# A change to a kernel

A Trainium2 kernel in Tile. Each change is traced through the code before it is run; then its result is given, and at the end why.

## The inputs

From the reference program:

~~~python
D_MODEL = 1024
BATCH = 1
SEQ = 512
DEPTH = 2
CHUNK = 64
Q_BLOCK = 128
N_MIXERS = 2
ATTN_HEADS = 8
ATTN_HEAD_DIM = 64
ATTN_WIDTH = ATTN_HEADS * 2 * ATTN_HEAD_DIM
ROPE_DIM = ATTN_HEAD_DIM // 4
ROPE_THETA = 500000.0
CONV_WIDTH = 3
CONV_CH = D_MODEL
D_FF = -(-8 * D_MODEL // (3 * 256)) * 256
ALPHA = (2 * DEPTH) ** 0.25
BETA = (8 * DEPTH) ** -0.25
N_ATTN_LAYERS = (DEPTH + 1) // 2
N_CONV_LAYERS = DEPTH // 2
LN_EPS = 1e-5
NEG_INF = -1e30
DEPTH_2 = 1
N_HEADS_ATTN = 8
N_KV_HEADS = 2
HEAD_DIM_ATTN = 64
ATTN_GROUP = N_HEADS_ATTN // N_KV_HEADS
WINDOW = 128
ATTN_BLOCK = WINDOW
N_REL_BUCKETS = 32
REL_MAX_DISTANCE = 128
N_HEADS_MLSTM = 4
HEAD_DIM_MLSTM = 128
MLSTM_CHUNK = 64
CONV_WIDTH_2 = 5
ATTN_Q_W = N_HEADS_ATTN * HEAD_DIM_ATTN
ATTN_KV_W = N_KV_HEADS * HEAD_DIM_ATTN
MLSTM_W = N_HEADS_MLSTM * HEAD_DIM_MLSTM
MLSTM_GATE_W = 2 * 2 * N_HEADS_MLSTM
MERGE_W = 2 * D_MODEL
D_IN_PROJ = sum(IN_SPLITS)
N_GROUPS = 4
EXPERTS_PER_GROUP = 8
TOP_K_EXPERT = 2
def setup_inputs(seed=0):
    out = dict(first_inputs(seed))
    for name, value in second_inputs(seed + 1).items():
        if name != "x":
            out[name + "_2"] = value
    return out
def setup_inputs(seed=0):
    import zlib
    import numpy as np
    out = dict(_drawn_inputs(seed))
    spreads = {}
    factors = {'attn_lambda_q2': 5.712,
     'attn_subln_g': 2.909,
     'norm1_g_2': 3.376,
     'attn_q_gain_2': 6.664,
     'attn_k_gain_2': 7.375,
     'attn_sink_2': 8.0,
     'mlstm_conv_b_2': 18.733,
     'mlstm_out_gain_2': 4.933,
     'merge_b_2': 7.072,
     'norm2_g_2': 2.704,
     'b_router_group_2': 3.343,
     'b_router_expert_2': 3.149}
    for name, (base, spread) in spreads.items():
        noise = np.random.default_rng([zlib.crc32(name.encode()), seed]).standard_normal(out[name].shape)
        drawn = base * np.exp(spread * noise) if base else spread * noise
        out[name] = __import__('jax').numpy.asarray(drawn.astype(out[name].dtype))
    for name, factor in factors.items():
        out[name] = (out[name] * factor).astype(out[name].dtype)
    return out
~~~

## The kernel

This version passes the check below. Parts that the changes do not touch are left out, as marked.

~~~python
import math
from contextlib import ExitStack
from itertools import chain, islice
import concourse.bass as bass
import concourse.tile as tile
from concourse import mybir
from concourse._compat import with_exitstack
F32 = mybir.dt.float32
F32R = mybir.dt.float32r
BF16 = mybir.dt.bfloat16
I32 = mybir.dt.int32
U32 = mybir.dt.uint32
# ... lines 13 to 18 left out
P = 128
T = 512
NT = T // P
D = 1024
KD = D // P
# ... lines 24 to 28 left out
NEG = -1e30
# ... lines 30 to 33 left out
def blocks_kernel(ctx: ExitStack, tc: tile.TileContext, a, out):
# ... lines 35 to 45 left out
    ring = dense.enter_context(tc.tile_pool(name="ring", bufs=2))
    def pbank(tag, name="pb"):
        return psum.tile([P, T], F32, tag=tag, name=name)
    def split(hi, lo, src):
        act.activation(hi, src, AF.Copy)
        dve.tensor_tensor(out=lo, in0=src, in1=hi.bitcast(F32), op=ALU.subtract)
    class Weights:
        def __init__(self):
            self.plan, self.raw, self.parts, self.n = [], {}, {}, 0
        def add(self, src, kt, cols, gain=None):
            self.plan.append((src, kt, cols, gain))
        def load(self, i):
            if i < len(self.plan) and i not in self.raw:
                src, kt, cols, gain = self.plan[i]
                raw = ring.tile([P, kt, cols], F32, tag="raw", name="raw")
                if callable(src):
                    src(raw)
                else:
                    for k0, k1 in ((0, kt // 2), (kt // 2, kt)) if i == 0 else ((0, kt),):
                        nc.sync.dma_start(raw[:, k0:k1], src[k0 * P:k1 * P].rearrange("(k p) c -> p k c", p=P))
                if gain is not None:
                    nc.gpsimd.tensor_tensor(out=raw, in0=raw, in1=gain().unsqueeze(2).to_broadcast([P, kt, cols]),
                                            op=ALU.mult)
                self.raw[i] = raw
        def prepare(self, i):
            if i < len(self.plan) and i not in self.parts:
                self.load(i)
                src, kt, cols, _ = self.plan[i]
                hi = ring.tile([P, kt, cols], F32R, tag="whi", name="whi")
                lo = ring.tile([P, kt, cols], F32R, tag="wlo", name="wlo")
                hk = (kt + 1) // 2
                for k0, k1 in ((0, hk), (hk, kt))[:kt]:
                    split(hi[:, k0:k1], lo[:, k0:k1], self.raw[i][:, k0:k1])
                self.parts[i] = (hi, lo)
        def get(self):
            i = self.n
            self.n += 1
            self.prepare(i)
            self.load(i + 1)
            self.prepare(i + 1)
            self.load(i + 2)
            return self.parts.pop(i)
    W = Weights()
    def weave(*streams):
        live = [[0, n, g] for g, n in streams]
        while live:
            e = min(live, key=lambda e: e[0] / e[1])
            e[0] += 1
            if next(e[2], live) is live:
                live.remove(e)
    def run(gen):
        for _ in gen:
            pass
    def mm3(ps, ah, al, bh, bl, start, stop):
        pe.matmul(ps, al, bh, start=start, stop=False)
        pe.matmul(ps, ah, bl, start=False, stop=False)
        pe.matmul(ps, ah, bh, start=False, stop=stop)
    def rsqrt(dst, src, n, eps, scale=1.0):
        h = small.tile([P, n], F32, tag="rs_v", name="rs_v")
        dve.tensor_scalar(out=h, in0=src, scalar1=0.5 * scale, scalar2=0.5 * eps, op0=ALU.mult, op1=ALU.add)
        newton(dst, h, n)
    def newton(dst, h, n):
# ... lines 108 to 112 left out
        for _ in range(3):
# ... lines 114 to 129 left out
    def to_T_half(xt, src, t, g):
        ps = psum.tile([P, 4, P], F32, tag="m", name="tp")
        for j in range(4):
            pe.transpose(ps[:, j, :], src[:, j * P:(j + 1) * P], ident)
        split(xt[0][:, 4 * g:4 * g + 4, t * P:(t + 1) * P],
              xt[1][:, 4 * g:4 * g + 4, t * P:(t + 1) * P], ps)
    def to_T(xt, src, t):
        for g in range(2):
            to_T_half(xt, src[:, g * 512:(g + 1) * 512], t, g)
    VEC = {}
    vecs = const.tile([P, P], F32, tag="vecs", name="vecs")
    def load_vectors(pool):
# ... lines 142 to 154 left out
        act.activation(vecs, vps, AF.Copy)
# ... lines 156 to 160 left out
    def make_bias(pool):
# ... lines 162 to 166 left out
        ps = pbank("m", "bps")
        pe.matmul(ps[0:8], tab, oh, start=True, stop=True)
        sb = pool.tile([8, T], F32, tag="pr1", name="sb")
        act.activation(sb, ps[0:8], AF.Copy)
        nc.gpsimd.dma_start(bias_dram, sb)
    class Norm:
# ... lines 173 to 183 left out
        def tile(self, t):
            x, s = X[:, t, :], self.sums[:, t]
            nm = small.tile([P, 2], F32, tag="lnm", name="lnm")
            for i, c in enumerate((HALF_MEAN, 1.0)):
                dve.tensor_scalar(out=nm[:, i:i + 1], in0=s[:, 0:1], scalar1=s[:, 1:2], scalar2=-c / D,
                                  op0=ALU.add, op1=ALU.mult)
            ss = small.tile([P, 2], F32, tag="nss", name="nss")
            for hh in range(2):
                act.activation(self.scr, x[:, hh * 512:(hh + 1) * 512], AF.Square, scale=HALF_MEAN,
                               bias=nm[:, 0:1], accum_out=ss[:, hh:hh + 1])
            dve.scalar_tensor_tensor(out=x, in0=x, scalar=nm[:, 1:2], in1=self.g, op0=ALU.add, op1=ALU.mult)
            rs = rms_scale(ss, LN_EPS)
            dve.scalar_tensor_tensor(out=x, in0=x, scalar=rs, in1=self.b, op0=ALU.mult, op1=ALU.add)
    HALF_MEAN = (0.5 / D) ** 0.5
    def rms_half(t, hh, ss, scr):
        act.activation(scr, X[:, t, hh * 512:(hh + 1) * 512], AF.Square, scale=HALF_MEAN,
# ... lines 200 to 210 left out
    def plan_out(w, nk, first=None):
        for half, pp in enumerate(out_parts(nk)):
            for k0, kt in (first if half == 0 and first else pp):
                W.add(w[k0 * P:(k0 + kt) * P, half * 512:(half + 1) * 512], kt, 512)
    def out_half0(kh, kl, nk, fin, first=None):
        banks = [None] * NT
        seen = 0
        for k0, kt in first or out_parts(nk)[0]:
            wh, wl = W.get()
            for t in range(NT):
                if banks[t] is None:
                    banks[t] = pbank("g", "po")
                for k in range(kt):
                    mm3(banks[t], kh[:, k0 + k, t * P:(t + 1) * P], kl[:, k0 + k, t * P:(t + 1) * P],
                        wh[:, k, :], wl[:, k, :], seen + k == 0, seen + k == nk - 1)
                if seen + kt == nk:
                    fin(t, 0, banks[t])
                yield
            seen += kt
    def out_half1(kh, kl, nk, fin, done):
        pp = out_parts(nk)[1]
        banks = [None] * NT
        seen = 0
        for k0, kt in pp[:-2]:
            wh, wl = W.get()
            for t in range(NT):
                if banks[t] is None:
                    banks[t] = pbank("g", "po")
                for k in range(kt):
                    mm3(banks[t], kh[:, k0 + k, t * P:(t + 1) * P], kl[:, k0 + k, t * P:(t + 1) * P],
                        wh[:, k, :], wl[:, k, :], seen + k == 0, False)
                yield
            seen += kt
        ws = [(k0, kt) + W.get() for k0, kt in pp[-2:]]
        for t in range(NT):
            if banks[t] is None:
                banks[t] = pbank("g", "po")
            s = seen
            for k0, kt, wh, wl in ws:
                for k in range(kt):
                    mm3(banks[t], kh[:, k0 + k, t * P:(t + 1) * P], kl[:, k0 + k, t * P:(t + 1) * P],
                        wh[:, k, :], wl[:, k, :], s == 0, s == nk - 1)
                    s += 1
# ... lines 254 to 259 stand in the diff
            for evac, (wh, wl) in zip(evacs, ws):
                ps = psum.tile([P, 256], F32, tag="g", name="pq")
                for k in range(KD):
                    mm3(ps, xt[0][:, k, t * P:(t + 1) * P], xt[1][:, k, t * P:(t + 1) * P],
                        wh[:, k, :], wl[:, k, :], k == 0, k == KD - 1)
                evac(t, ps)
                yield
# ... lines 267 to 284 stand in the diff
        load_xt(t)
    with tc.tile_pool(name="att", bufs=2, side="right", reuse_waits="tile") as ap_, \
            tc.tile_pool(name="att1", bufs=1, side="right", reuse_waits="tile") as a1:
        V = a1.tile([P, NT, D], F32, tag="V", name="V")
        oT = (a1.tile([P, KD, T], F32R, tag="oh", name="oh"), a1.tile([P, KD, T], F32R, tag="ol", name="ol"))
        plan_out(a["attn_w_o"][0], KD, WO_FIRST)
        def rotary(x):
            v = x.rearrange("p t (c e) -> p t c e", e=64)
            x1, x2 = v[:, :, :, 0:8], v[:, :, :, 8:16]
            cc = rope[:, 0].unsqueeze(2).to_broadcast([P, NT, 4, 8])
            ss = rope[:, 1].unsqueeze(2).to_broadcast([P, NT, 4, 8])
            tmp = ap_.tile([P, 4, NT * 4, 8], F32, tag="pr1", name="rt")
            tmp = [tmp[:, i].rearrange("p (t c) e -> p t c e", c=4) for i in range(4)]
            for o, i0, i1 in ((0, x1, cc), (1, x2, ss), (2, x2, cc), (3, x1, ss)):
                dve.tensor_tensor(out=tmp[o], in0=i0, in1=i1, op=ALU.mult)
# ... lines 300 to 313 stand in the diff
                pe.transpose(ps[:, t * P:(t + 1) * P], qk[n, h // 2][:, t, h % 2 * P:(h % 2 + 1) * P], ident)
            return ps
        def head_start(h):
            kT = ap_.tile([P, 2, T], F32R, tag="kT", name="kT")
            qT = ap_.tile([P, 2, 2, T], F32R, tag="qT", name="qT")
            up, down = slice(0, 64), slice(64, P)
            ps = head_turned("k", h)
            for c, rows in enumerate((up, down)):
                split(kT[up, c], kT[down, c], ps[rows])
            ps = head_turned("q", h)
            for c, rows in enumerate((up, down)):
                split(qT[up, c, 0], qT[down, c, 0], ps[rows])
                split(qT[down, c, 1], qT[up, c, 1], ps[rows])
            return dict(kT=kT, qT=qT, o=ap_.tile([P, NT, P], F32, tag="o", name="o"),
                        ss=ap_.tile([P, NT], F32, tag="ss", name="ss"))
        def head_scores(u):
            t, qT, kT = u["t"], u["qT"], u["kT"]
            nk = (t + 1) * P
            mx = small.tile([P, 2], F32, tag="mx", name="mx")
            sm = small.tile([P, 2], F32, tag="sm", name="sm")
            S = []
            for c in range(2):
                s = pbank("m", "sc")
                for i in (1, 0):
                    pe.matmul(s[:, :nk], qT[:, c, i, t * P:(t + 1) * P], kT[:, c, :nk], start=i == 1, stop=i == 0)
                dve.memset(s[0:64, nk - 64:nk], NEG)
                dve.reduce_max(out=mx[:, c:c + 1], in_=s[:, :nk], axis=AX.X)
                S.append(s)
            dve.tensor_scalar(out=mx, in0=mx, scalar1=-0.125, scalar2=None, op0=ALU.mult)
            pr = [ap_.tile([P, T], F32, tag=f"pr{c}", name="pr") for c in range(2)]
            for c in range(2):
                act.activation(pr[c][:, :nk], S[c][:, :nk], AF.Exp, bias=mx[:, c:c + 1], scale=0.125,
# ... lines 346 to 354 left out
        def head_turn(u):
            pr, t = u["pr"], u["t"]
            nk = (t + 1) * P
            pt = pbank("m", "pta")
            for b in range(t + 1):
                pe.transpose(pt[:, b * P:(b + 1) * P], pr[:, b * P:(b + 1) * P], ident)
            u["aT"] = ap_.tile([P, T], F32, tag="aT", name="aT", bufs=1)
            act.activation(u["aT"][:, :nk], pt[:, :nk], AF.Copy)
        def head_values(u):
            h, t, rc, o, ss, aT = (u[n] for n in ("h", "t", "rc", "o", "ss", "aT"))
            po = pbank("m", "pov")
            for b in range(t + 1):
                pe.matmul(po[:, :P], aT[:, b * P:(b + 1) * P], V[:, b, h * P:(h + 1) * P],
                          start=b == 0, stop=b == t)
            act.activation(o[:, t, :], po[:, :P], AF.Copy, scale=rc[:, 0:1])
            act.activation(po[:, P:2 * P], po[:, :P], AF.Square, scale=rc[:, 0:1], accum_out=ss[:, t:t + 1])
# ... lines 371 to 377 left out
        def head_out(u, t0, t1):
            h, o, sl = u["h"], u["o"], slice(t0 * P, t1 * P)
            pt = pbank("m", "pto")
            for t in range(t0, t1):
                pe.transpose(pt[:, t * P:(t + 1) * P], o[:, t, :], ident)
            act.activation(oT[0][:, h, sl], pt[:, sl], AF.Copy, scale=gsub)
            dve.scalar_tensor_tensor(out=oT[1][:, h, sl], in0=pt[:, sl], scalar=gsub,
                                     in1=oT[0][:, h, sl].bitcast(F32), op0=ALU.mult, op1=ALU.subtract)
        def attend():
# ... lines 387 to 390 left out
            for i in range(n + 2):
                if i < n:
# ... lines 393 to 398 left out
                    yield
                if i > 1:
# ... lines 401 to 403 left out
                    yield
                if 0 < i <= n:
                    head_turn(units[i - 1])
                    yield
                if i - 3 in ends:
                    head_out(units[i - 3], *ends[i - 3])
            yield
            head_out(units[n - 1], *ends[n - 1])
        norm0 = Norm(a["ln1_g"][0], a["ln1_b"][0])
        gsub = a1.tile([P, 1], F32, tag="gsub", name="gsub")
        nc.sync.dma_start(gsub, a["attn_subln_g"].rearrange("a b -> b a"))
        rope = a1.tile([P, 2, NT, 8], F32, tag="rope", name="rope")
        nc.sync.dma_start(rope, a["c_rope"].rearrange("(t p) c e -> p c t e", p=P))
        lv = ap_.tile([P, 6, 64], F32, tag="pr1", name="lv")
        for i, n in enumerate(("q1", "k1", "q2", "k2")):
            nc.sync.dma_start(lv[:, i, :], bcast_rows(a["attn_lambda_" + n], 64))
        first_v = proj_v(0)
        for t in range(NT):
            split(xt[0][:, :, t * P:(t + 1) * P], xt[1][:, :, t * P:(t + 1) * P],
                  X[:, t, :].rearrange("p (k e) -> p k e", e=P))
            load_x(t)
            next(first_v)
        run(first_v)
        act.mul(gsub, gsub, 1.0 - LAM_INIT)
        lp = lv[:, 4:6]
        dve.tensor_tensor(out=lp, in0=lv[:, 0:4:2, :], in1=lv[:, 1:4:2, :], op=ALU.mult)
        lam2 = a1.tile([P, 2], F32, tag="lam2", name="lam2")
        dve.reduce_sum(out=lam2, in_=lp, axis=AX.X)
        act.activation(lam2, lam2, AF.Exp)
        nlam = a1.tile([P, 1], F32, tag="nlam", name="nlam")
        dve.tensor_tensor(out=nlam, in0=lam2[:, 1:2], in1=lam2[:, 0:1], op=ALU.subtract)
        dve.tensor_scalar(out=nlam, in0=nlam, scalar1=LAM_INIT, scalar2=None, op0=ALU.subtract)
        with tc.manual_schedule(engines={ET.PE}):
            run(proj_qk(0))
# ... lines 438 to 444 stand in the diff
        run(att)
        run(fill)
        xt = new_xt()
        def done0(t, xt=xt):
            norm0.tile(t)
            to_T(xt, X[:, t, :], t)
        run(out_half1(oT[0], oT[1], KD, norm0.residual, done0))
    def plan_cols(w, c0, n=256, gain=None):
        W.add(w[:, c0:c0 + n], KD, n, gain)
    def proj_T(xt, evac, nk=KD):
        wh, wl = W.get()
        for f in range(2):
            ps = pbank("g", "pT")
            for k in range(nk):
                mm3(ps, wh[:, k, f * P:(f + 1) * P], wl[:, k, f * P:(f + 1) * P],
                    xt[0][:, k], xt[1][:, k], k == 0, k == nk - 1)
            evac(f, ps)
            yield
    def proj_T_first(xt, *evacs):
        ws = [W.get() for _ in evacs]
        ps = [[pbank("g", "pT") for _ in range(2)] for _ in evacs]
        for h0, h1 in ((0, 256), (256, 512)):
            for c, (wh, wl) in enumerate(ws):
                for f in range(2):
                    for k in range(KD):
                        mm3(ps[c][f][:, h0:h1], wh[:, k, f * P:(f + 1) * P], wl[:, k, f * P:(f + 1) * P],
                            xt[0][:, k, h0:h1], xt[1][:, k, h0:h1], k == 0, k == KD - 1)
                    if h1 == 512:
                        evacs[c](f, ps[c][f])
    def plan_ffn(l):
        for c in range(KF // 2):
            plan_cols(a["ffn_w_gate"][l], 256 * c)
            plan_cols(a["ffn_w_up"][l], 256 * c)
        plan_out(a["ffn_w_down"][l], KF)
    def swiglu(l, xt, norm, done, prep=None):
        with tc.tile_pool(name="ffn", bufs=1, side="right", reuse_waits="tile") as fp, \
                tc.tile_pool(name="ffw", bufs=2, side="right", reuse_waits="tile") as fw:
            hh = fp.tile([P, KF, T], F32R, tag="hh", name="hh")
            hl = fp.tile([P, KF, T], F32R, tag="hl", name="hl")
            for c in range(KF // 2):
                sg = [fw.tile([P, T], F32, tag=f"sg{f}", name="sg", bufs=1) for f in range(2)]
                def gate(f, ps):
                    act.activation(sg[f], ps, AF.Silu)
# ... lines 488 to 490 left out
                if c == 0:
                    proj_T_first(xt, gate, up)
                else:
                    run(proj_T(xt, gate))
                    run(proj_T(xt, up))
            if prep is not None:
# ... lines 497 to 502 left out
    def done1(t, xt=xn):
        norm1.tile(t)
        to_T(xt, X[:, t, :], t)
# ... lines 506 to 509 left out
    swiglu(0, xt, norm1, done1)
    xt = xn
    with tc.tile_pool(name="cnv", bufs=1, side="right", reuse_waits="tile") as cp, \
            tc.tile_pool(name="cnw", bufs=2, side="right", reuse_waits="tile") as cw:
# ... lines 514 to 517 left out
        for c in range(4):
            cg = [cw.tile([P, T], F32, tag=f"cg{f}", name="cg") for f in range(2)]
            yy = [cw.tile([P, T], F32, tag=f"yy{f}", name="yy") for f in range(2)]
            def cgate(f, ps):
                act.activation(cg[f], ps, AF.Copy)
# ... lines 523 to 533 left out
            if c == 0:
                proj_T_first(xt, cgate, conv)
            else:
                run(proj_T(xt, cgate))
                run(proj_T(xt, conv))
            run(proj_T(xt, bgate))
        plan_ffn(1)
        norm2 = Norm(a["ln1_g"][1], a["ln1_b"][1])
        xt = new_xt()
        def done2(t, xt=xt):
            norm2.tile(t)
            to_T(xt, X[:, t, :], t)
        run(out_half0(yT[0], yT[1], KD, norm2.residual))
        run(out_half1(yT[0], yT[1], KD, norm2.residual, done2))
    norm3 = Norm(a["ln2_g"][1], a["ln2_b"][1])
    h1 = new_xt()
    nw = {}
    def prep3(pool):
        nw["pool"] = pool
    def done3(t, xt=h1):
        norm3.tile(t)
        pool = nw["pool"]
        scr = pool.tile([P, 512], F32, tag="sg0", name="scr", bufs=1)
        ss = small.tile([P, 2], F32, tag="nss", name="nss")
        for hh in range(2):
            rms_half(t, hh, ss, scr)
        rs = rms_scale(ss, RMS_EPS)
        for hh in range(2):
            y = pool.tile([P, 512], F32, tag=f"sg{hh}", name="h1", bufs=1)
            cs = slice(hh * 512, (hh + 1) * 512)
            act.activation(y, X[:, t, cs], AF.Copy, scale=rs)
            to_T_half(xt, y, t, hh)
    GATE_ROWS = ((0, 0), (32, 8), (64, 4), (96, 12))
    def gate_weights(dst):
        raw = ml.tile([P, KD, 16], F32, tag="gmr", name="gmr")
        nc.gpsimd.dma_start(raw, a["w_in_2"][0][:, 2816:2832].rearrange("(k p) c -> p k c", p=P))
        nc.gpsimd.memset(dst, 0.0)
        for col, src in GATE_ROWS:
            dve.tensor_copy(dst[:, :, col:col + 4], raw[:, :, src:src + 4])
    def plan_block2():
# ... lines 574 to 588 stand in the diff
                W.add(wb[:, 256 * c:256 * c + 256], 4, 256)
        plan_out(a["w_out_2"][0], KD)
    def norm1_gain():
        c = VEC["norm1_g_2"]
        return vecs[:, c:c + KD]
    plan_block2()
    swiglu(1, xt, norm3, done3, prep3)
    lnx.close()
    left = ctx.enter_context(ExitStack())
    ml = left.enter_context(tc.tile_pool(name="ml", bufs=1, side="right", reuse_waits="tile"))
    mid = ctx.enter_context(ExitStack())
    yp = mid.enter_context(tc.tile_pool(name="yp", bufs=1, reuse_waits="tile"))
    mq = ml.tile([P, 4, T], F32, tag="mq", name="mq")
    mk = ml.tile([P, 4, T], F32, tag="mk", name="mk")
    va_ = ml.tile([P, NT, 4, P + 1], F32, tag="mv", name="mv")
    nc.gpsimd.memset(va_[:, :, :, P:P + 1], 1.0)
    grow = ml.tile([P, T], F32, tag="grow", name="grow")
    om = ml.tile([P, NT, 512], F32, tag="om", name="om")
    yT = (yp.tile([P, 4, T], F32R, tag="yh", name="yh"), yp.tile([P, 4, T], F32R, tag="yl", name="yl"))
    wp = ctx.enter_context(ExitStack())
    w1 = wp.enter_context(tc.tile_pool(name="w1", bufs=1, side="right", reuse_waits="tile"))
    w2 = wp.enter_context(tc.tile_pool(name="w2", bufs=2, side="right", reuse_waits="tile"))
    wgain = w1.tile([P, 2], F32, tag="wgain", name="wgain")
    for i, key in enumerate(("attn_q_gain_2", "attn_k_gain_2")):
        nc.gpsimd.dma_start(wgain[:, i:i + 1], bass.AP(tensor=a[key].tensor, offset=a[key].offset,
                                                       ap=[[0, 2], [1, 64], [1, 1]]))
    dve.tensor_scalar(out=wgain[:, 0:1], in0=wgain[:, 0:1], scalar1=0.125, scalar2=None, op0=ALU.mult)
    sink = w1.tile([P, 8], F32, tag="sink", name="sink")
    nc.gpsimd.dma_start(sink, bcast_rows(a["attn_sink_2"], 8))
    bias = w1.tile([P, 8, 384], F32, tag="bias", name="bias")
    nc.gpsimd.dma_start(bias, bass.AP(tensor=bias_dram.tensor, offset=bias_dram.offset,
                                      ap=[[1, P], [T, 8], [1, 384]]))
    kT = w1.tile([P, 2, 2, T], F32R, tag="kT", name="kT")
    qa = w1.tile([P, NT, 512], F32, tag="qa", name="qa")
    kv = w1.tile([P, NT, 256], F32, tag="kv", name="kv")
    def head_norm(x, n):
        v = x.rearrange("p t (h e) -> p t h e", e=64)
        ss = w1.tile([P, NT, n], F32, tag="hss", name="hss")
        for t in range(NT):
            sq = w2.tile([P, n, 64], F32, tag="sb", name="sq")
            dve.tensor_tensor(out=sq, in0=v[:, t], in1=v[:, t], op=ALU.mult)
            dve.reduce_sum(out=ss[:, t], in_=sq, axis=AX.X)
        ssf = ss.rearrange("p t h -> p (t h)")
        rs = w1.tile([P, NT, n], F32, tag="hrs", name="hrs")
        rsqrt(rs.rearrange("p t h -> p (t h)"), ssf, NT * n, RMS_EPS, 1.0 / 64)
        for t in range(NT):
# ... lines 635 to 642 stand in the diff
        nc.gpsimd.memset(cw_[i][:, 0:2], 0.0)
        nc.gpsimd.memset(cw_[i][:, T + 2:T + 4], 0.0)
    hb = yp.tile([P, 24], F32, tag="hb", name="hb")
    dve.tensor_scalar(out=hb, in0=vecs[:, VEC["mlstm_conv_b_2"]:VEC["mlstm_conv_b_2"] + 24], scalar1=0.5,
                      scalar2=None, op0=ALU.mult)
    def proj_qk_m():
        for c in range(4):
            def conv5(f, ps):
                ch = 2 * c + f
                x = cw_[f]
                act.activation(x[:, 2:T + 2], ps, AF.Copy)
                y = w2.tile([P, T], F32, tag="cy", name="cy", bufs=1)
                dve.tensor_scalar(out=y, in0=x[:, 0:T], scalar1=vec("mlstm_conv_w_2", ch),
                                  scalar2=vec("mlstm_conv_b_2", ch), op0=ALU.mult, op1=ALU.add)
                for i in range(1, 5):
                    dve.scalar_tensor_tensor(out=y, in0=x[:, i:T + i], scalar=vec("mlstm_conv_w_2", 8 * i + ch),
                                             in1=y, op0=ALU.mult, op1=ALU.add)
                dst = (mq if ch < 4 else mk)[:, ch % 4, :]
                act.activation(dst, y, AF.Tanh, scale=0.5)
# ... lines 662 to 670 stand in the diff
        b = a["mlstm_gate_b_2"]
        for col, src in GATE_ROWS:
            nc.gpsimd.dma_start(gb_[col:col + 4], bass.AP(tensor=b.tensor, offset=b.offset + src,
                                                          ap=[[1, 4], [1, 1]]))
        gh, gl = W.get()
        ps = pbank("g", "pgm")
        for k in range(KD):
            mm3(ps, gh[:, k], gl[:, k], h1[0][:, k, :], h1[1][:, k, :], k == 0, k == KD - 1)
        act.activation(grow, ps, AF.Identity, bias=gb_)
        yield
    def window_attn():
        up, down = slice(0, 64), slice(64, P)
        def turn(x):
            ps = pbank("m", "wt")
            for t in range(NT):
                pe.transpose(ps[:, t * P:(t + 1) * P], x[:, t], ident)
            return ps
        def parts(dst, rows_hi, rows_lo, ps, rows, i):
            gain = wgain[rows, i:i + 1]
            act.activation(dst[rows_hi], ps[rows], AF.Copy, scale=gain)
            dve.scalar_tensor_tensor(out=dst[rows_lo], in0=ps[rows], scalar=gain, in1=dst[rows_hi].bitcast(F32),
                                     op0=ALU.mult, op1=ALU.subtract)
        ps = turn(kv[:, :, 0:P])
        for g, rows in enumerate((up, down)):
            parts(kT[:, g, 0], up, down, ps, rows, 1)
            parts(kT[:, g, 1], down, up, ps, rows, 1)
        yield
        def queries(i):
            ps = turn(qa[:, :, i * P:(i + 1) * P])
            qT = w2.tile([P, 2, T], F32R, tag="qT", name="qT")
            for j, rows in enumerate((up, down)):
                parts(qT[:, j], up, down, ps, rows, 0)
            return qT
        qTs = {0: queries(0)}
        yield
        units = [dict(t=t, g=i // 2, i=i) for i in range(4) for t in range(NT)]
        for n in range(len(units) + 1):
            if n < len(units):
# ... lines 709 to 713 left out
                yield
            if n > 0:
                yield from window_values(units[n - 1])
    def window_scores(u):
# ... lines 718 to 722 left out
        for j in range(2):
            s = pbank("m", "ws")
# ... lines 725 to 727 left out
            dve.tensor_tensor_reduce(out=sb[:, j, :nk], in0=s[:, :nk], in1=bias[:, h0 + j, 384 - off - nk:384 - off][:, ::-1],
                                     scale=1.0, scalar=NEG, op0=ALU.add, op1=ALU.max,
# ... lines 730 to 742 left out
    def window_values(u):
# ... lines 744 to 746 left out
        for j in range(2):
            pt = pbank("m", "wpt")
            for b in range(nb):
                pe.transpose(pt[:, b * P:(b + 1) * P], sb[:, j, b * P:(b + 1) * P], ident)
            p_ = w2.tile([P, 384], F32, tag="pT", name="pT")
            act.activation(p_[:, :nb * P], pt[:, :nb * P], AF.Copy)
            pT.append(p_)
        yield
        po = psum.tile([P, 2, 64], F32, tag="m", name="wpo")
        for j in range(2):
            for b in range(nb):
                pe.matmul(po[:, j, :], pT[j][:, b * P:(b + 1) * P], kv[:, lo + b, P + 64 * g:P + 64 * g + 64],
                          start=b == 0, stop=b == nb - 1)
        dve.tensor_tensor(out=ya[:, t, 64 * h0:64 * h0 + 128].rearrange("p (h e) -> p h e", e=64),
                          in0=po,
                          in1=u["rd"].unsqueeze(2).to_broadcast([P, 2, 64]), op=ALU.mult)
        yield
    def branch_T(y, scales=None):
        for i in range(4):
            ps = pbank("m", "btp")
            for t in range(NT):
                pe.transpose(ps[:, t * P:(t + 1) * P], y[:, t, i * P:(i + 1) * P], ident)
            if scales is None:
                split(yT[0][:, i, :], yT[1][:, i, :], ps)
            else:
                act.activation(yT[0][:, i, :], ps, AF.Copy, scale=scales(i))
                dve.scalar_tensor_tensor(out=yT[1][:, i, :], in0=ps, scalar=scales(i),
                                         in1=yT[0][:, i, :].bitcast(F32), op0=ALU.mult, op1=ALU.subtract)
            yield
    run(proj_attn())
    head_norm(qa, 8)
    head_norm(kv[:, :, 0:P], 2)
    ya = qa
    def gemms():
        yield from proj_qk_m()
        yield from proj_v_m()
# ... lines 783 to 795 stand in the diff
    m1 = mp.enter_context(tc.tile_pool(name="m1", bufs=1, side="right", reuse_waits="tile"))
    neg_dram = dram.tile([8, T], F32, name="neg_dram")
    acol = m1.tile([P, 10, 64], F32, tag="acol", name="acol")
    floor = m1.tile([P, NT, 64], F32, tag="floor", name="floor")
    tri = m1.tile([P, 2, P], F32, tag="tri", name="tri")
    nc.gpsimd.dma_start(tri, a["c_tri"].rearrange("c s t -> s c t"))
    PAIRS = [(0, 1), (1, 2), (2, 3), (0, 2), (1, 3), (0, 3)]
    FW, BW = slice(0, 4), slice(32, 36)
    def tl(t):
        return slice(t * P, (t + 1) * P)
    def gate_rows():
        gp = ExitStack()
        g1 = gp.enter_context(tc.tile_pool(name="g1", bufs=1, side="right", reuse_waits="tile"))
        z = grow[64:128]
        e = g1.tile([P, T], F32, tag="e", name="e")
        l = g1.tile([P, T], F32, tag="l", name="l")
        dve.scalar_tensor_tensor(out=e[64:128], in0=z, scalar=-1.0, in1=z, op0=ALU.mult, op1=ALU.max)
        act.activation(e[64:128], e[64:128], AF.Exp, scale=-1.0)
        act.activation(e[64:128], e[64:128], AF.Ln, bias=1.0)
        dve.scalar_tensor_tensor(out=l[64:128], in0=z, scalar=0.0, in1=e[64:128], op0=ALU.min, op1=ALU.subtract)
        lf = g1.tile([64, T], F32, tag="lf", name="lf")
        act.activation(lf, l[64:128], AF.Copy)
        L = g1.tile([64, T], F32, tag="L", name="L")
        M = g1.tile([64, T], F32, tag="M", name="M")
        one = g1.tile([64, P], F32, tag="one", name="one")
        zero = g1.tile([64, P], F32, tag="zero", name="zero")
        R = g1.tile([64, 6, P], F32, tag="R", name="R")
        for x, c in ((L, 0.0), (M, 0.0), (one, 1.0), (zero, 0.0), (R, 0.0)):
            nc.gpsimd.memset(x, c)
        yield
        for t in range(NT):
            dve.tensor_tensor_scan(out=L[FW, tl(t)], data0=one[FW], data1=lf[FW, tl(t)], initial=0.0,
                                   op0=ALU.mult, op1=ALU.add)
# ... lines 829 to 849 left out
        yield
# ... lines 851 to 858 left out
        for n, (lo, hi) in enumerate(PAIRS):
# ... lines 860 to 862 left out
        yield
        ps = psum.tile([P, 2, NT, 64], F32, tag="m", name="gps")
# ... lines 865 to 867 left out
        act.activation(acol[:, 0:4, :], ps[:, 0], AF.Copy)
        act.activation(floor, ps[:, 1], AF.Exp, scale=-1.0)
        ps = psum.tile([P, 6, 64], F32, tag="m", name="gps2")
        for n in range(6):
            pe.transpose(ps[:, n, :], R[:, n, :], ident[:64, :64])
        act.activation(acol[:, 4:10, :], ps, AF.Copy)
        gp.close()
        yield
    def mlstm_head(h):
# ... lines 877 to 888 left out
        yield
        prev = None
        for i in range(NT + 1):
            if i < NT:
# ... lines 893 to 914 left out
                yield
            if prev is not None:
                n, Qp = prev
                ov = psum.tile([P, 2, 256], F32, tag="m", name="ov")
                for j in range(n + 1):
                    pe.matmul(ov[:, 0, 0:P + 1], Qp[:, j, :], va_[:, j, h, :], start=j == 0, stop=j == n)
                for j in range(n, NT):
                    pe.matmul(ov[:, 1, 0:P + 1], Qp[:, j + 1, :], va_[:, j, h, :], start=j == n, stop=j == NT - 1)
# ... lines 923 to 927 left out
                act.activation(hh[:, n, :], ov[:, 0, 0:P], AF.Copy, scale=den[:, 0:1])
# ... lines 929 to 932 left out
                yield
# ... lines 934 to 936 left out
        for t in range(NT):
            o = om[:, t, h * P:(h + 1) * P]
            dve.scalar_tensor_tensor(out=o, in0=hh[:, t, :], scalar=rs[:, t:t + 1], in1=o,
                                     op0=ALU.mult, op1=ALU.mult)
        yield
# ... lines 942 to 946 left out
    def merge(i, out_cb):
        for c in range(4):
            def gate(f, ps):
                k = VEC["merge_b_2"] - VEC["mlstm_conv_b_2"] + 8 * i + 2 * c + f
                act.activation(tg[f], ps, AF.Tanh, scale=0.5, bias=hb[:, k:k + 1])
            yield from proj_T(h1, gate)
            yield from proj_T(yT, lambda f, ps: out_cb(2 * c + f, tg[f], ps), nk=4)
    def merge_a(d, g, ps):
        dve.scalar_tensor_tensor(out=ua[:, d, :], in0=g, scalar=1.0, in1=ps, op0=ALU.add, op1=ALU.mult)
    def mlstm():
        for h in range(4):
            yield from mlstm_head(h)
    weave((merge(0, merge_a), 16), (mlstm(), 40))
    run(branch_T(om, lambda i: vec("mlstm_out_gain_2", i)))
# ... lines 961 to 978 left out
    EXPERT_W = (("w_expert_gate_2", 4, DX), ("w_expert_up_2", 4, DX), ("w_expert_down_2", 2, D))
    pieces = {}
    NP2 = 4
    RING = [("pcs", "piece")] * 6 + [("ring", t) for t in ("raw", "raw", "whi", "whi", "wlo", "wlo")] \
        + [("pcs2", "piece")] * NP2
    pools = {"pcs": pcs, "ring": ring}
    PIECES = ((0, 0), (1, 0), (0, 1), (1, 1), (2, 0), (2, 1))
    def piece_tile(n, place):
        pool, tag = RING[place % len(RING)]
        _, rows, cols = EXPERT_W[PIECES[n % 6][0]]
        return pools[pool].tile([P, rows, cols], F32, tag=tag, name="piece", bufs=RING.count((pool, tag)))
# ... lines 990 to 993 left out
    def load_pieces(end):
        for n in range(sum(len(got) for got in pieces.values()), min(end, 6 * E_)):
            e, (i, hh) = n // 6, PIECES[n % 6]
            key, rows, _ = EXPERT_W[i]
# ... lines 998 to 1044 left out
    ss2 = [small.tile([P, 2], F32, tag="nss4", name="nss", bufs=4) for _ in range(NT)]
    xT = {}
    def turn_half(t, hh):
        xT[t, hh] = r2.tile([P, 4, P], F32, tag="xT", name="xT", bufs=3)
        ps = psum.tile([P, 4, P], F32, tag="m", name="rtp")
        for j in range(4):
            pe.transpose(ps[:, j, :], X[:, t, (4 * hh + j) * P:(4 * hh + j + 1) * P], ident)
        act.activation(xT[t, hh], ps, AF.Copy)
    def route(t):
# ... lines 1054 to 1075 left out
        for hh in range(2):
            cs = slice(hh * 512, (hh + 1) * 512)
            hf = r2.tile([P, 512], F32, tag="hf", name="hf", bufs=1)
            dve.scalar_tensor_tensor(out=hf, in0=X[:, t, cs], scalar=rs, in1=n2g[:, cs], op0=ALU.mult, op1=ALU.mult)
            split(*(h[:, t, cs].rearrange("p (k n) -> p n k", n=P) for h in (h2h, h2l)),
# ... lines 1081 to 1083 left out
    def one_hot(g, ts=slice(0, NT)):
# ... lines 1085 to 1094 left out
    def place(t):
# ... lines 1096 to 1099 left out
        one_hot(0, slice(t, t + 1))
        if t == 0:
            first.extend(psum.tile([P, 2, GRP * SLOTS], F32, tag="g", name="fst") for _ in range(4))
        oh = groups[0][0]
        for d in range(KD):
            for part, h in enumerate((h2l, h2h)):
                pe.matmul(first[d // 2][:, d % 2], h[:, t, d * P:(d + 1) * P], oh[:, t],
                          start=t + part + d % 2 == 0, stop=t == NT - 1 and part == 1 and d % 2 == 1)
# ... lines 1108 to 1112 left out
    wo2 = [W.get() for _ in range(2)]
    for t in range(NT):
        ps = pbank("m", "po")
        for i, (wh, wl) in enumerate(wo2):
            for k in range(4):
                kk = 4 * i + k
                mm3(ps, uT[0][:, kk, t * P:(t + 1) * P], uT[1][:, kk, t * P:(t + 1) * P],
                    wh[:, k, :], wl[:, k, :], kk == 0, kk == KD - 1)
# ... lines 1121 to 1138 left out
    for i, ps in enumerate(first):
        act.activation(groups[0][1][:, 2 * i:2 * i + 2, :], ps, AF.Copy)
# ... lines 1141 to 1163 left out
    for i, s_ in enumerate((s1, s2)):
# ... lines 1165 to 1170 left out
    act.activation(tw3[:, :, :, 0], tok.unsqueeze(2).to_broadcast([P, NT, E_]), AF.Copy)
    act.activation(tw[:, :, 3 * E_:], tok.unsqueeze(2), AF.Copy)
# ... lines 1173 to 1179 left out
    def gather(oh, xg, n, d0, d1):
        per = T // n
        for d in range(d0, d1, per):
            ps = psum.tile([P, per, n], F32, tag="m", name="gat")
            for i in range(per):
                cs = slice((d + i) * P, (d + i + 1) * P)
                for t in range(NT):
                    for part, h in enumerate((h2l, h2h)):
                        pe.matmul(ps[:, i, :], h[:, t, cs], oh[:, t], start=t == 0 and part == 0,
                                  stop=t == NT - 1 and part == 1)
            act.activation(xg[:, d:d + per, :], ps, AF.Copy)
    LOW, HIGH = slice(0, 64), slice(64, 128)
    def slot_rows(n, oh, wt, idx, w):
        ps = psum.tile([SLOTS, n, 4], F32, tag="m", name="sr")
# ... lines 1194 to 1198 left out
        act.activation(w, ps[:, :, 1], AF.Copy)
# ... lines 1200 to 1208 left out
    def hidden(xs, pc_, w, s=None):
        gu = pbank("g", "gu")
# ... lines 1211 to 1214 left out
        s = x2.tile([SLOTS, T], F32, tag="s", name="s") if s is None else s
        gate, up = (gu[r].rearrange("s (n k) -> s n k", k=4) for r in (HIGH, LOW))
        sv = s.rearrange("s (k n) -> s n k", k=4)
        act.activation(sv, gate, AF.Silu)
        dve.scalar_tensor_tensor(out=sv, in0=sv, scalar=w, in1=up, op0=ALU.mult, op1=ALU.mult)
        return s
    def turned(s):
        ps = psum.tile([P, 4, SLOTS], F32, tag="m", name="htp")
# ... lines 1223 to 1225 left out
        act.activation(hT, ps, AF.Copy)
        return hT
    def down(hT, pc_, idx):
        y = pbank("g", "y")
        for f in range(4):
            st = dict(start=f == 0, stop=f == 3)
            for c, rows in enumerate((LOW, HIGH)):
                pe.matmul(y[rows], hT[:, f, :], pc_[4 + f // 2][:, f % 2, c * 512:(c + 1) * 512], **st)
        yt = scr[LOW, next(turn) % 2, :]
        for c, rows in enumerate((LOW, HIGH)):
            act.activation(yt[:, c * 512:(c + 1) * 512], y[rows], AF.Copy)
# ... lines 1237 to 1245 left out
    def late_hidden(oh, wt, pc_):
        xr = scr[LOW, 2, :]
        for c in range(2):
            ps = pbank("m", "lg")
            for t in range(NT):
                for part, h in enumerate((h2l, h2h)):
                    pe.matmul(ps[LOW], oh[:, t], h[:, t, c * 512:(c + 1) * 512],
                              start=t == 0 and part == 0, stop=t == NT - 1 and part == 1)
            act.activation(xr[:, c * 512:(c + 1) * 512], ps[LOW], AF.Copy)
        slot_rows(1, lambda t, r: oh[:, t], wt, late_i, late_w)
        xg = scr[:, 3, 0:T].rearrange("p (k n) -> p k n", n=SLOTS)
        ps = psum.tile([P, KD, SLOTS], F32, tag="m", name="ltp")
        for k in range(KD):
            pe.transpose(ps[:, k, :], xr[:, k * P:(k + 1) * P], ident[:64, :64])
        act.activation(xg, ps, AF.Copy)
# ... lines 1261 to 1265 left out
    def remaining_blocks():
        n = nc.values_load(cnt2[0:1, E_:E_ + 1], min_val=0, max_val=T // SLOTS - 2)
        with tc.If(n > 0):
            with tc.For_i(0, E_ // G_, 1) as e0, tc.For_i(0, G_, 1) as e1:
# ... lines 1270 to 1273 left out
                with tc.For_i(0, m, 1):
                    pc_ = {}
                    for n in range(6):
                        i, hh = PIECES[n]
                        key, rows, _ = EXPERT_W[i]
# ... lines 1279 to 1351 left out
def kernel(**inputs):
    import numpy as np
    import concourse.bacc as bacc
    from concourse.bass_utils import run_bass_kernel_spmd
# ... lines 1356 to 1364 left out
~~~

## The check

Each version is built for the chip and then run in the instruction-level simulator with its race detector on. The run must end, and the outputs must be finite and agree with the reference within bounds. A version can fail by a data race, a semaphore race, a deadlock, NaN or inf, wrong values, a read of memory that it has not written, or a refusal by the build. The simulator fills memory that was never written with NaN and refuses most reads of bytes that still belong to an earlier tile. Tile gives a tile its slot at its first write; tiles of one tag take their slots in the order in which the code first writes them, while other ready work may be reordered; a deadlock over slots is found when the kernel is built. The race detector takes semaphore waits and drains, with what follows from them, as order. Queue order serves between TensorE's matmuls and transposes, except in the row-tile case below; on another engine it does not order a compute instruction's write after an earlier compute instruction's read, whatever the distance. It also counts as data races, when nothing orders them, two engines on one PSUM bank and 32-partition quadrant, reads included; two matmuls from different row tiles of one tiling mode into one bank and quadrant; and two Pool instructions in which different Q7 cores both read or both write the same 16 partitions, the cores being counted from each operand's start partition. A wait on an engine's compute instruction covers its earlier compute instructions. Most reads of SBUF or PSUM bytes last written under another tensor's name are refused, padding included.

## Change 1, to the kernel above

~~~diff
--- before.py
+++ after.py
@@ -254,6 +254,32 @@
             fin(t, 1, banks[t])
             done(t)
             yield
+    def plan_wide(w, gain=None):
+        for k0 in (0, 4):
+            W.add(w[k0 * P:(k0 + 4) * P], 4, 512, gain and (lambda k0=k0: gain()[:, k0:k0 + 4]))
+    def proj_wide(xt, evac, whole=False):
+        banks = [None] * NT
+        def part(t, j, w):
+            if banks[t] is None:
+                banks[t] = pbank("g", "pq")
+            for k in range(4):
+                kk = 4 * j + k
+                mm3(banks[t], xt[0][:, kk, t * P:(t + 1) * P], xt[1][:, kk, t * P:(t + 1) * P],
+                    w[0][:, k, :], w[1][:, k, :], kk == 0, kk == KD - 1)
+            if j == 1:
+                evac(t, banks[t])
+        if whole:
+            ws = [W.get() for _ in range(2)]
+            for t in range(NT):
+                for j in range(2):
+                    part(t, j, ws[j])
+                    yield
+        else:
+            for j in range(2):
+                w = W.get()
+                for t in range(NT):
+                    part(t, j, w)
+                    yield
     def proj_tm(xt, *evacs):
         ws = [W.get() for _ in evacs]
         for t in range(NT):
@@ -267,18 +293,22 @@
     xt = new_xt()
     wq = a["attn_w_qkv"][0]
     def plan_v(c):
-        W.add(wq[:, 2048 + 256 * c:2304 + 256 * c], KD, 256)
+        plan_wide(wq[:, 2048 + 512 * c:2560 + 512 * c])
     def plan_qk(c):
-        W.add(wq[:, 256 * c:256 * c + 256], KD, 256)
-        W.add(wq[:, 1024 + 256 * c:1280 + 256 * c], KD, 256)
-    ATT_WEAVE = ((12, 21), (12, 24), (10, 21), (2, 9), (4, 9), (4, 12), (7, 2))
+        for k0 in (0, 4):
+            def load(raw, k0=k0):
+                for i in range(2):
+                    nc.sync.dma_start(raw[:, :, 256 * i:256 * i + 256],
+                                      wq[k0 * P:(k0 + 4) * P, 1024 * i + 256 * c:1024 * i + 256 * c + 256]
+                                      .rearrange("(k p) c -> p k c", p=P))
+            W.add(load, 4, 512)
+    ATT_WEAVE = ((8, 14), (8, 24), (8, 13), (8, 12), (4, 21), (4, 12), (7, 2))
     WO_FIRST = [(0, 4), (4, 2), (6, 1), (7, 1)]
     plan_v(0)
     for c in range(4):
+        if c == 3:
+            plan_v(1)
         plan_qk(c)
-        if c in (1, 2):
-            plan_v(c)
-    plan_v(3)
     load_xt(0)
     W.load(0)
     for t in range(1, NT):
@@ -300,14 +330,18 @@
             dve.tensor_tensor(out=x1, in0=tmp[0], in1=tmp[1], op=ALU.subtract)
             dve.tensor_tensor(out=x2, in0=tmp[2], in1=tmp[3], op=ALU.add)
         def proj_v(c):
-            yield from proj_tm(xt, lambda t, ps: act.activation(V[:, t, 256 * c:256 * c + 256], ps, AF.Copy))
+            yield from proj_wide(xt, lambda t, ps: act.activation(V[:, t, 512 * c:512 * c + 512], ps, AF.Copy))
         qk = {}
         def proj_qk(pair):
-            for n in "qk":
-                x = ap_.tile([P, NT, 256], F32, tag=n, name=n, bufs=2 if n == "q" else 1)
-                yield from proj_tm(xt, lambda t, ps: act.activation(x[:, t, :], ps, AF.Copy))
-                rotary(x)
-                qk[n, pair] = x
+            x = {n: ap_.tile([P, NT, 256], F32, tag=n, name=n, bufs=2 if n == "q" else 1) for n in "qk"}
+            def evac(t, ps):
+                for i, n in enumerate("qk"):
+                    act.activation(x[n][:, t, :], ps[:, 256 * i:256 * i + 256], AF.Copy)
+                if t == NT - 1:
+                    for n in "qk":
+                        rotary(x[n])
+                        qk[n, pair] = x[n]
+            yield from proj_wide(xt, evac)
         def head_turned(n, h):
             ps = pbank("m", "pt" + n)
             for t in range(NT):
@@ -438,7 +472,7 @@
             load_vectors(ap_)
             make_bias(ap_)
         wo = out_half0(oT[0], oT[1], KD, norm0.residual, WO_FIRST)
-        fill = chain(proj_qk(1), proj_v(1), proj_qk(2), proj_v(2), proj_qk(3), proj_v(3), wo)
+        fill = chain(proj_qk(1), proj_qk(2), proj_v(1), proj_qk(3), wo)
         att = attend()
         for parts, steps in ATT_WEAVE:
             weave((islice(fill, parts), parts), (islice(att, steps), steps))
@@ -574,15 +608,13 @@
         w = a["w_in_2"][0]
         def cols(c0):
             plan_cols(w, c0, gain=norm1_gain)
-        for c in range(3):
-            cols(256 * c)
+        plan_wide(w[:, 0:512], norm1_gain)
+        cols(512)
         for c in range(4):
             cols(768 + 256 * c)
-        for c in range(2):
-            cols(1792 + 256 * c)
+        plan_wide(w[:, 1792:2304], norm1_gain)
         W.add(gate_weights, KD, P, norm1_gain)
-        for c in range(2):
-            cols(2304 + 256 * c)
+        plan_wide(w[:, 2304:2816], norm1_gain)
         for i, wb in enumerate((a["w_branch_attn_2"][0], a["w_branch_mlstm_2"][0])):
             for c in range(4):
                 cols(2832 + 1024 * i + 256 * c)
@@ -635,8 +667,7 @@
             dve.tensor_tensor(out=v[:, t], in0=v[:, t], in1=rs[:, t].unsqueeze(2).to_broadcast([P, n, 64]),
                               op=ALU.mult)
     def proj_attn():
-        yield from proj_tm(h1, *[lambda t, ps, c=c: act.activation(qa[:, t, 256 * c:256 * c + 256], ps, AF.Copy)
-                                 for c in range(2)])
+        yield from proj_wide(h1, lambda t, ps: act.activation(qa[:, t, :], ps, AF.Copy), whole=True)
         yield from proj_tm(h1, lambda t, ps: act.activation(kv[:, t, :], ps, AF.Copy))
     cw_ = [w2.tile([P, T + 4], F32, tag=f"cin{i}", name="cin", bufs=1) for i in range(2)]
     for i in range(2):
@@ -662,9 +693,8 @@
                 dve.scalar_tensor_tensor(out=dst, in0=dst, scalar=1.0, in1=y, op0=ALU.add, op1=ALU.mult)
             yield from proj_T(h1, conv5)
     def proj_v_m():
-        for c in range(2):
-            yield from proj_tm(h1, lambda t, ps: act.activation(
-                va_[:, t, 2 * c:2 * c + 2, 0:P], ps.rearrange("p (h e) -> p h e", e=P), AF.Copy))
+        yield from proj_wide(h1, lambda t, ps: act.activation(
+            va_[:, t, :, 0:P], ps.rearrange("p (h e) -> p h e", e=P), AF.Copy))
     def proj_gates():
         gb_ = small.tile([P, 1], F32, tag="gmb", name="gmb", bufs=1)
         nc.gpsimd.memset(gb_, 0.0)
@@ -783,13 +813,10 @@
         yield from proj_gates()
     weave((gemms(), 17), (window_attn(), 50))
     def proj_o():
-        for c in range(2):
-            cs = slice(256 * c, 256 * c + 256)
-            def gate(t, ps):
-                act.activation(om[:, t, cs], ps, AF.Tanh, scale=0.5)
-                dve.tensor_scalar(out=om[:, t, cs], in0=om[:, t, cs], scalar1=0.5, scalar2=0.5,
-                                  op0=ALU.mult, op1=ALU.add)
-            yield from proj_tm(h1, gate)
+        def gate(t, ps):
+            act.activation(om[:, t], ps, AF.Tanh, scale=0.5)
+            dve.tensor_scalar(out=om[:, t], in0=om[:, t], scalar1=0.5, scalar2=0.5, op0=ALU.mult, op1=ALU.add)
+        yield from proj_wide(h1, gate)
     weave((proj_o(), 8), (branch_T(ya), 4))
     wp.close()
     mp = ctx.enter_context(ExitStack())
~~~

### Trace

**Step 1. Hunks in order.**
- `plan_wide` and `proj_wide`: pieces of [P,4,512]; up to four `"g"` PSUM banks open over two pieces.
- `plan_v`, `plan_qk`, `ATT_WEAVE`, plan order: same ring tags, new DMA sources, new weave counts.
- `proj_v`, `proj_qk`: V evacuated in 512 columns; q and k share a bank; both `rotary` calls happen at the last evacuation.
- `fill`: order qk1, qk2, v1, qk3, wo.
- `plan_block2`, `proj_attn`, `proj_v_m`, `proj_o`: wide forms for `qa`, `va_`, `om`.

**Step 2. Does the plan order match consumption?** The attention plan is v0, qk0, qk1, qk2, v1 (added at `c == 3` before `plan_qk(3)`), qk3, then WO. Consumption is `proj_v(0)`, `proj_qk(0)`, then `chain(proj_qk(1), proj_qk(2), proj_v(1), proj_qk(3), wo)`. Each v and qk projection takes two `W.get()` calls and each of their plans adds two entries. For block 2 the plan is wide (2), `cols(512)` (1), four m columns, wide (2), gates (1), wide (2). The consumers are `proj_attn` 2+1, `proj_qk_m` 4, `proj_v_m` 2, gates 1, `proj_o` 2. The gate entry stays tenth, so `gate_weights` meets `ml` as late as before. The orders agree.

**Step 3. Shapes and indices.** A wide piece is 4·512·4 = 8 KiB per partition, as 8·256·4 was, so the ring does not grow. Piece 0 loads k ranges (0,2) and (2,4). `wq` columns for v reach 2560+512 = 3072, the end. The qk loader writes raw columns 256i from source 1024i+256c, and `evac` reads `ps[:, 256 * i:256 * i + 256]` for "q" then "k"; the layout matches. `k0=k0` binds each loader, and `c` is the parameter of its call. The gain lambda gives [P,4], broadcast to [P,4,512]. `va_[:, t, :, 0:P]` is [P,4,128] against 512 split as (h e). All legal.

**Step 4. Accumulation.** In `part`, start is true only at kk = 0 in the first product of `mm3`, stop only at kk = 7. The second piece continues in the same `banks[t]` with kk = 4..7. Each t has its own 2 KiB bank, so no other start clears its written bits; the Trainium skill's PSUM page says a first matmul clears the whole bank's bits in the quadrants it writes. Four `"g"` banks at once are already needed by `out_half0` and by `proj_T_first`, so the tag holds four.

**Step 5. Ring with `whole=True`.** Two gets in a row make the second get write a third `whi` before the first piece's matmuls are coded. That third tile waits for its slot until those matmuls end; they need only pieces 0 and 1, both already split. No cycle. In the other mode, piece 0's matmuls are all coded before the get at j = 1 asks for a third tile.

**Step 6. Is each `qk` entry set before its head starts?** The attend loop yields once at i = 0, twice at i = 1, three times from i = 2, by its printed yields. The attend loop yields once at i = 0, twice at i = 1, three times from i = 2 to 31, by its printed yields. Steps before i = 6 are 1+2+12 = 15, so head 2 starts in step 16; head 4 in 40, head 6 in 64. Lines 393-398 are left out. The cumulative attention counts are 14, 38, 51, 63, 84, 96, 98. qk1 ends in stage 1, qk2 by 38, qk3 by 63. `evac` sets the key before the eighth yield, so `islice` stopping after eight does not leave it unset.

**Step 7. Is V written before heads 4-7 read it?** `proj_v(1)` is fill steps 17-24, all of stage 3, ending by attention step 51. Unit 16 is head 4 with t = 0; its values come at i = 18, after 21+30 = 51 steps, in step 53. The write precedes. Heads 0-3 use `proj_v(0)`, finished by `run(first_v)`. During that interleave, `next(first_v)` at t reads only xt columns of t, split just before.

**Step 8. WO reads.** Piece (0,4) now starts at stage 5, after step 63. Head 3's `head_out` follows i = 18, at step 55. Piece (4,2) starts after 84; head 5 ends around step 79. Piece (6,1) starts after 96; head 6 ends around 91. In stage 7, with weights 7 and 2, fill takes four steps before the second attention step completes, and that step carries the final `head_out`; the fifth fill step starts piece (7,1). The order holds.

**Step 9. Can `k` with one slot deadlock?** k(p+1) is evacuated before head 2p+1 has turned k(p): in stage 1 the fifth fill step falls after 7 attention steps, while head 1 starts in step 10. The write waits for those transposes, which use `"m"` banks and need nothing from fill. The danger is tag `"pr1"`, shared by `rotary` and `pr[1]`: a k rotary coded before that head start would block later units' `pr1`, hence `"m"` banks, hence the head start.
- Stage 1: the eighth fill step needs a/14 ≥ 7/8, a = 13; head 1 started in step 4.
- Stage 2: a = 21 of 24; head 3 starts in step 28, stage step 14.
- Stage 4: a = 11 of 12; head 5 starts in step 52, stage step 1.

Each rotary comes after the head start, so the cycle does not form.

**Step 10. Two rotary tiles back to back on two `pr1` slots.** The second may wait for a unit's `pr1`. At worst that is freed by `head_turn(i)`, coded after the next unit's scores. Those scores hold at most two `"m"` banks, the second until its Exp gets `pr1`; the values bank and the turn bank are the other two. With `"g"` at four of eight banks, four for `"m"` are presumable, though the pool line is left out; three would serve. The turn proceeds, the slot frees.

**Step 11. Remaining consumers.** gemms yield 8+8+1 = 17 and `proj_o` 8, as the weaves state. PE manual order covers `proj_qk(0)`, whose banks wait only on V evacuations by ScalarE. `om` is written by Tanh, then scaled by VectorE on the same tile, ordered by Tile. Evacuations from `"g"` and work on `"m"` are in different banks.

**Step 12. Weighing.** No fault was found. The riskiest new access is the k evacuation into a one-slot tag with both rotaries at the end; `ATT_WEAVE`'s first entries with `if t == NT - 1:` close it. Hidden attend lines are the remaining risk. The forecast is that it passes.

Verdict before the run: it passes the check (chance of passing: 87 in 100).

### Result

The version passed the check.

## Why change 1 passed

A near version read memory that it had not written, or went out of bounds:

~~~text
RuntimeError: Attempt to read data for sbuf tensor ol_97 (id: 14) accessed memory that's uninitialized
~~~

From that version to this one:

~~~diff
--- before.py
+++ after.py
@@ -303,5 +303,5 @@
                                       .rearrange("(k p) c -> p k c", p=P))
             W.add(load, 4, 512)
-    ATT_WEAVE = ((8, 14), (8, 24), (8, 13), (8, 12), (4, 15), (4, 12), (7, 7))
+    ATT_WEAVE = ((8, 14), (8, 24), (8, 13), (8, 12), (4, 21), (4, 12), (7, 2))
     WO_FIRST = [(0, 4), (4, 2), (6, 1), (7, 1)]
     plan_v(0)
~~~

The easiest place to break is `wo`: `out_half0` reads `oT[0]` and `oT[1]` by head, and only `head_out` writes them. Tile orders a read after a write that was coded earlier, so each WO piece must be coded after its heads' `head_out`. Only the counts in `ATT_WEAVE` ensure that.

By the printed yields of `attend`, and with four units to a head (the unit list and `ends` are left out), head 5's last `head_out` runs in attention step 79, head 6's in 91 and head 7's in 98. In this version attention has taken 84 steps before piece (4, 2), 96 before (6, 1), and 98 before (7, 1). In the last stage the second of two attention steps comes between fill steps four and five.

The near version's sums are 78, 90 and 97. `weave` gives a tie to its first stream, the fill, so piece (4, 2) is coded before step 79. The first product of `mm3` takes `al`, which is `oT[1]`, named "ol"; the message names `ol_97`. The likely read is head 5's part, one step early. Pieces (6, 1) and (7, 1) would also be early; no run shows them separately. The deciding rule, that unwritten bytes may as a rule not be read, is the check's, and the message shows it applied.

On a chip. No chip run of this version is shown, and a pass in the simulator leaves that open.

The trace in hindsight. The forecast was right. Step 8 decided it: the counts 63, 84, 96 and 98 against steps 55, 79, 91 and 98 recount exactly, and so does the order of the last seven fill steps. Step 12 ranks the one-slot `k` tag as the riskiest access, though the near version broke at the WO read that step 8 had closed. Steps 6 to 9 rest on the left-out lines of `attend` for the unit order and `ends`; step 10 rests on the left-out PSUM pool line ("four for `"m"` are presumable"). The pass settles, for the build and simulator, the slot doubts of steps 9 and 10 and the head starts of step 6.

To carry over. When a change regroups projections that are interleaved with attention by step counts, recount for each output-projection piece whether the last `head_out` it needs is coded earlier, ties in `weave` included.
